# A change to a kernel

A Trainium2 kernel in Tile. Each change is traced through the code before it is run; then its result is given, and at the end why.

## The inputs

From the reference program:

~~~python
D_MODEL = 1024
BATCH = 1
SEQ = 256
DEPTH = 2
CHUNK = 64
N_MIXERS = 2
N_ATTN_LAYERS = (DEPTH + 1) // 2
N_REC_LAYERS = DEPTH // 2
N_HEADS = 16
HEAD_DIM = D_MODEL // N_HEADS
LEFT_CHUNKS = 8
BAND_CHUNKS = LEFT_CHUNKS + 1
BAND = BAND_CHUNKS * CHUNK
MAX_REL_DIST = 128
N_REL = 2 * MAX_REL_DIST + 1
NEG_INF = -1e30
D_RNN = D_MODEL
N_RG_BLOCKS = 8
RG_BLOCK = D_RNN // N_RG_BLOCKS
CONV_WIDTH = 4
RG_C = 8.0
D_FF = 4 * D_MODEL
RMS_EPS = 1e-6
DEPTH_2 = 1
HEAD_DIM_2 = 64
ATTN_WIDTH = D_MODEL // 2
N_ATTN_HEADS = ATTN_WIDTH // HEAD_DIM_2
N_KV_HEADS = 2
KV_WIDTH = N_KV_HEADS * HEAD_DIM_2
WINDOW = 128
BLOCK = 128
ROPE_THETA = 500000.0
ROTARY_DIM = HEAD_DIM_2 // 4
POOL_WINDOWS = (2, 4, 8, 16)
N_POOL_GROUPS = len(POOL_WINDOWS)
POOL_WIDTH = D_MODEL // 2
POOL_GROUP_WIDTH = POOL_WIDTH // N_POOL_GROUPS
MIX_WIDTH = ATTN_WIDTH + POOL_WIDTH
IN_WIDTH = ATTN_WIDTH + 2 * KV_WIDTH + POOL_WIDTH
D_FF_2 = 2816
EPS = 1e-6
_drawn_inputs = setup_inputs
def setup_inputs(seed=0):
    out = dict(first_inputs(seed))
    for name, value in second_inputs(seed + 1).items():
        if name != "x":
            out[name + "_2"] = value
    return out
def setup_inputs(seed=0):
    import zlib
    import numpy as np
    out = dict(_drawn_inputs(seed))
    spreads = {}
    factors = {'rec_b_ga': 28.226,
     'rec_b_gx': 8.0,
     'rec_b_o': 4.418,
     'sink_logits_2': 30.501,
     'ffn2_norm_2': 3.067}
    for name, (base, spread) in spreads.items():
        noise = np.random.default_rng([zlib.crc32(name.encode()), seed]).standard_normal(out[name].shape)
        drawn = base * np.exp(spread * noise) if base else spread * noise
        out[name] = jnp.asarray(drawn.astype(out[name].dtype))
    for name, factor in factors.items():
        out[name] = (out[name] * factor).astype(out[name].dtype)
    return out
~~~

## The kernel

This version passes the check below. Parts that the changes do not touch are left out, as marked.

~~~python
from collections import deque
from contextlib import ExitStack, contextmanager, nullcontext
import concourse.bass as bass
import concourse.tile as tile
from concourse import mybir
from concourse._compat import with_exitstack
from concourse.masks import make_identity
F32 = mybir.dt.float32
F32R = mybir.dt.float32r
AF = mybir.ActivationFunctionType
ALU = mybir.AluOpType
P = 128
T = 256
D = 1024
KD = D // P
EPS = 1e-6
NEG = -1e30
MOST = 3.0e38
NFF = 32
NFF2 = 22
URGENT = 1000
WHOLE = slice(0, 512)
HALVES = slice(0, 256), slice(256, 512)
AHEAD = 3
AFTER = ((3, 4), (4, 6))
TAIL = 5
T_N = (5, 6)
PARKED = {4: 0, 8: 1, 12: 2, 20: 3}
C_BIN, C_CW, C_CB, C_BGA, C_BGX, C_AP, C_PS = 0, 16, 48, 56, 64, 72, 80
N_COL = 84
R_MIX0, R_MLP0, R_MIX1, R_MLP1, R_FIN, R_FFN1, R_MIX2, R_FFN2, R_FIN2, R_BO = range(10)
def flat(ap):
    return ap.rearrange("p t n -> p (t n)")
def blk(x, n):
    return x[:, n * T : (n + 1) * T]
def run(gen):
    for _ in gen:
        pass
def weave(gen, n, side, late=0):
    done = 0
    for i, _ in enumerate(gen):
        upto = min(len(side), max(i + 1 - late, 0) * len(side) // n)
        while done < upto:
            side[done]()
            done += 1
    for f in side[done:]:
        f()
def rest():
    pass
class Core:
    def __init__(self, ctx, tc, a):
        self.tc = tc
        self.nc = nc = tc.nc
        self.a = a
        def pool(name, bufs, **kw):
            return ctx.enter_context(tc.tile_pool(name=name, bufs=bufs, **kw))
        self.const = pool("const", 1)
        self.raw = pool("raw", 4)
# ... lines 59 to 67 left out
        self.ps = pool("ps", 8, space=bass.MemoryType.PSUM)
        self.ident = self.const.tile([P, P], F32, name="ident")
        make_identity(nc, self.ident)
        self.mhalf = self.const.tile([P, 1], F32, name="mhalf")
        nc.vector.memset(self.mhalf, -0.5)
        self.h = [self.const.tile([P, D], F32, name=f"h{t}") for t in range(2)]
        self.plan, self.at, self.loaded, self.fetched = [], {}, 0, 0
        self.high, self.low, self.held, self.hold = {}, {}, deque(), False
        self.side, self.step = deque(), 0
        self.primed, self.home, self.limit, self.gate = [], {}, None, None
    def psum(self, name):
        return self.ps.tile([P, 512], F32, tag="ps", name=name)
    def slot(self, name):
        return self.big.tile([P, 2048], F32, tag="big", name=name)
    def split(self, hi, lo, src):
        high = self.nc.scalar.activation(hi, src, AF.Copy).ins
        return high, self.rest(lo, src, hi)
    def rest(self, lo, src, hi):
        return self.nc.vector.tensor_tensor(
            out=lo, in0=src, in1=hi.bitcast(F32), op=ALU.subtract
        ).ins
    def planned(self, name, src, n=1024):
        for i in range(src.shape[0]):
            self.at[name, i] = len(self.plan)
            self.plan.append((name, i, src[i], n))
    def load(self, upto):
        while self.loaded < min(len(self.plan), upto, self.limit or upto):
            nm, j, src, n = self.plan[self.loaded]
            if (nm, j) in self.high:
                self.loaded += 1
                continue
            self.fetch(self.loaded + 1)
            raw = self.home.pop((nm, j))
            hi = self.wh.tile([P, 1024], F32R, tag="wh", name=f"wh_{nm}_{j}")
            self.nc.scalar.activation(hi[:, :n], raw[:, :n], AF.Copy)
            self.high[nm, j] = hi
            self.held.append((nm, j, n, raw, hi))
            if not self.hold:
                self.lows()
            self.loaded += 1
    def park(self, name, i):
        src = self.plan[self.at[name, i]][2]
        raw = self.raw.tile([P, 1024], F32, tag="raw", name=f"raw_{name}_{i}")
        self.fed = self.nc.sync.dma_start(raw, src).ins
        both = self.big.tile([P, 2048], F32R, tag="big", name=f"wp_{name}_{i}")
        hi, lo = both[:, :1024], both[:, 1024:]
        self.split(hi, lo, raw)
        self.high[name, i], self.low[name, i] = hi, lo
    def fetch(self, upto):
        for i in range(max(self.loaded, self.fetched), upto):
            nm, j, src, n = self.plan[i]
            raw = self.raw.tile([P, 1024], F32, tag="raw", name=f"raw_{nm}_{j}")
            self.fed = self.nc.sync.dma_start(raw[:, :n], src).ins
            self.home[nm, j] = raw
            self.fetched = i + 1
    def lows(self, n=None):
        while self.held and n != 0:
            n = n and n - 1
            nm, j, n, raw, hi = self.held.popleft()
            lo = self.wl.tile([P, 1024], F32R, tag="wl", name=f"wl_{nm}_{j}")
            self.rest(lo[:, :n], raw[:, :n], hi[:, :n])
            self.low[nm, j] = lo
    def weights(self, name, i, low=False):
        self.load(self.at[name, i] + (1 if self.hold else 1 + AHEAD))
        if low and (name, i) not in self.low:
            self.lows()
        return (self.low if low else self.high)[name, i]
    def approach(self, name, i):
        self.end = self.at[name, i] + 1
        while self.end < len(self.plan) and self.plan[self.end][:2] in self.high:
            self.end += 1
        self.fetch(self.end + 2)
        with self.tc.issue_after(self.gate) if self.gate is not None else nullcontext():
            self.load(self.end + 2)
        self.hold, self.gate = True, None
    def nearer(self, n):
        with self.tc.issue_after(self.squared):
            self.load(self.end + n)
    def release(self):
        if self.hold:
            self.hold = False
            with self.behind():
                self.lows()
    @contextmanager
    def behind(self):
        with self.tc.issue_after(self.turned[0]), self.tc.issue_after(self.turned[1]):
            yield
    def urgent(self):
        return self.tc.high_priority(offset=URGENT)
    def first(self, f):
        with self.urgent():
            f()
    def prime(self, func, after=None):
        o = self.sm.tile([P, 1], F32, tag="prime", name=f"prime_{len(self.primed)}")
        self.primed.append(func)
        with self.tc.issue_after(after) if after is not None else nullcontext():
            self.nc.scalar.activation(o, self.mhalf, func)
    def gain(self, row, name):
        t = self.gb.tile([P, D], F32, tag="gb", name=name)
        with self.tc.issue_after(self.fed):
            self.nc.sync.dma_start(t, self.a["rows"][row : row + 1, :].to_broadcast([P, D]))
        return [t[:, n * 512 : (n + 1) * 512] for n in range(2)]
    def spread(self, row, name):
        nc = self.nc
        one = self.const.tile([1, P], F32, name="one")
        nc.vector.memset(one, 1.0)
        t = self.gb.tile([P, D], F32, tag="gb", name=f"row_{name}")
        nc.sync.dma_start(t[0:1, :], self.a["rows"][row : row + 1, :])
        out = []
        for n in range(2):
            out.append(self.psum(f"{name}_{n}"))
            nc.tensor.matmul(out[n], one, t[0:1, n * 512 : (n + 1) * 512], start=True, stop=True)
        return out
    def b_gen(self, xt, blocks, evac, fill=0, mid=(), late=(3, 4), whole=None):
        nc = self.nc
        def high(ps, chunk, fb, j, t=None):
            hi = self.weights(chunk[0], 2 * chunk[1] + j).rearrange("p (k n) -> p k n", n=256)
            for kk in range(4):
                k = 4 * j + kk
                if t is None:
                    o, x = ps, xt[:, k].rearrange("p t s n -> p (t s n)")
                else:
                    o, x = ps[:, t * T : (t + 1) * T], xt[:, k, t].rearrange("p s n -> p (s n)")
                nc.tensor.matmul(
                    o, hi[:, kk, fb * P : (fb + 1) * P], x, start=k == 0 and t != 1, stop=False
                )
        def low(ps, chunk, fb, j):
            lo = self.weights(chunk[0], 2 * chunk[1] + j, True).rearrange("p (k n) -> p k n", n=256)
            o = ps.rearrange("p (t s n) -> p t s n", t=2, s=2)[:, :, 0, :]
            for kk in range(4):
                k = 4 * j + kk
                nc.tensor.matmul(
                    o, lo[:, kk, fb * P : (fb + 1) * P], xt[:, k, :, 0, :], start=False, stop=k == KD - 1
                )
        def summed(ps, chunk, fb, j):
            hi, lo = (
                self.weights(chunk[0], 2 * chunk[1] + j, low).rearrange("p (k n) -> p k n", n=256)
                for low in (False, True)
            )
            for kk in range(4):
                k = 4 * j + kk
                for w, part in ((hi, 0), (hi, 1), (lo, 0)):
                    nc.tensor.matmul(
                        ps, w[:, kk, fb * P : (fb + 1) * P], xt[:, k, :, part, :],
                        start=k == 0 and w is hi and not part, stop=k == KD - 1 and w is lo,
                    )
        def done(chunk, fb, ps):
            evac(chunk[0], chunk[2] + fb, ps.rearrange("p (t s n) -> p t s n", t=2, s=2))
        mid = list(mid)
        first = [(c, fb) for c in blocks[:fill] for fb in range(2)]
        acc = []
        for i, (c, fb) in enumerate(first):
# ... lines 220 to 233 left out
        for i, ((c, fb), ps) in enumerate(zip(first, acc)):
# ... lines 235 to 266 left out
    def join(self, out, ps, name, bias=None, scale=1.0):
        nc = self.nc
        tb = self.tmp.tile([P, 2, P], F32, tag="tb", name=f"tb_{name}")
        if bias is None:
            nc.scalar.activation(tb, ps[:, :, 1, :], AF.Copy, scale=scale)
        else:
            nc.scalar.activation(tb, ps[:, :, 1, :], AF.Identity, bias=bias)
        if scale == 1.0:
            nc.vector.tensor_tensor(out=out, in0=ps[:, :, 0, :], in1=tb, op=ALU.add)
        else:
            nc.vector.scalar_tensor_tensor(
                out=out, in0=ps[:, :, 0, :], scalar=scale, in1=tb, op0=ALU.mult, op1=ALU.add
            )
    def stationary(self, name, src):
        parts = {}
        def chunk(i):
            if i not in parts:
                hl = [
                    self.lhs.tile([P, 512], F32R, tag=f"l{s}", name=f"l{s}_{name}_{i}") for s in range(2)
                ]
                with self.urgent():
                    self.split(hl[0], hl[1], src(i))
                parts[i] = hl
            return parts[i]
        def lhs(k, t, s):
            return chunk(k // 2)[s][:, (k % 2) * T + t * P : (k % 2) * T + (t + 1) * P]
        return lhs
    def a_gen(self, name, nk, lhs, evac, head=0, mid=(), tail=4, hook=(), late=0, half=False):
        nc = self.nc
        acc = {}
        def bank(t, n):
            if (t, n) not in acc:
                acc[t, n] = self.psum(f"a_{name}_{t}{n}")
            return acc[t, n]
        def high(k, t, n, part):
            w = self.weights(name, k)[:, n * 512 : (n + 1) * 512]
            nc.tensor.matmul(bank(t, n), lhs(k, t, part), w, start=k == 0 and not part, stop=False)
        def low(k, t, n):
            w = self.weights(name, k, True)[:, n * 512 : (n + 1) * 512]
            nc.tensor.matmul(bank(t, n), lhs(k, t, 0), w, start=False, stop=k == nk - 1)
        def mm(k, t, n):
            high(k, t, n, 0)
            high(k, t, n, 1)
            low(k, t, n)
        mid, hook = list(mid), list(hook)
        for t in range(2 if head else 0):
            for k in range(head):
                for part in range(2):
                    for n in range(2):
                        high(k, t, n, part)
                for n in range(2 if k else 0):
                    low(k - 1, t, n)
                if t == 0 and k >= head - 2 and mid:
                    mid.pop(0)()
                yield
            for n in range(2):
                low(head - 1, t, n)
        for f in mid:
            f()
        for k in range(head, nk - tail):
            for t in range(2):
                for n in range(2):
                    mm(k, t, n)
                yield
        normed = bool(hook)
        if normed:
            self.approach(name, nk - 1)
        for t in range(2):
            for n in range(2):
                for i, k in enumerate(range(nk - tail, nk)):
                    mm(k, t, n)
                    if t == 1 and n == 1 and i >= late and hook:
                        hook.pop(0)()
                        if not hook:
                            with self.urgent(), self.behind():
                                evac(1, 0, bank(1, 0), WHOLE)
                    if k == nk - 1 and not (hook and t and not n):
                        with self.urgent():
                            for cc in HALVES if half and t and n else (WHOLE,):
                                evac(t, n, bank(t, n)[:, cc], cc)
                        if normed:
                            self.nearer(AFTER[t][n])
                    yield
    def later(self, delay, f):
        self.side.append((self.step + delay, f))
    def stepped(self, gen):
        for _ in gen:
            self.step += 1
            while self.side and self.side[0][0] <= self.step:
                self.side.popleft()[1]()
            yield
    def flush(self):
        while self.side:
            self.side.popleft()[1]()
class Norm:
    def __init__(self, c, row, name, scale=None, spread=False):
        self.c, self.name, self.scale = c, name, scale
        self.g = (c.spread if spread else c.gain)(row, f"g_{name}")
        self.sums, self.hn = {}, {}
        self.x = None
    def evac(self, t, n, ps, cc=WHOLE):
        c, nc = self.c, self.c.nc
        h = self.part(c.h[t], n, cc)
        if self.scale is None:
            nc.vector.tensor_tensor(out=h, in0=ps, in1=h, op=ALU.add)
        else:
            nc.vector.scalar_tensor_tensor(
                out=h, in0=ps, scalar=self.scale, in1=h, op0=ALU.mult, op1=ALU.add
            )
        self.stat(t, n, cc)
        if n == 1 and cc.stop == 512:
            self.finish(t)
    def part(self, x, n, cc=WHOLE):
        return x[:, n * 512 + cc.start : n * 512 + cc.stop]
    def token(self, t):
        if t not in self.hn:
            self.hn[t] = self.c.tok.tile([P, D], F32, tag="hn", name=f"hn_{self.name}{t}")
        return self.hn[t]
    def stat(self, t, n, cc=WHOLE):
        self.square(t, self.part(self.c.h[t], n, cc), self.part(self.token(t), n, cc))
    def square(self, t, x, junk, i=0):
        c = self.c
        parts = self.sums.setdefault((t, i), [])
        ss = c.sm.tile([P, 1], F32, tag=f"ss{i}", name=f"ss{i}_{self.name}{t}_{len(parts)}", bufs=6)
        c.squared = c.nc.scalar.activation(
            junk, x, AF.Square, scale=1.0 / 32.0, accum_out=ss
        ).ins
        parts.append(ss)
    def sum(self, t, i=0, least=EPS):
        c = self.c
        parts = self.sums.pop((t, i))
        v = c.sm.tile([P, 1], F32, tag=f"v{i}", name=f"v{i}_{self.name}{t}")
        c.nc.vector.scalar_tensor_tensor(
            out=v, in0=parts[0], scalar=least, in1=parts[1], op0=ALU.add, op1=ALU.add
        )
        for ss in parts[2:]:
            c.nc.vector.tensor_tensor(out=v, in0=v, in1=ss, op=ALU.add)
        return v
    def power(self, v, name):
        r = self.c.sm.tile([P, 1], F32, tag="r", name=f"r_{name}")
        self.c.nc.gpsimd.tensor_tensor(out=r, in0=v, in1=self.c.mhalf, op=ALU.pow)
        return r
    def finish(self, t):
        r = self.power(self.sum(t), f"{self.name}{t}")
        for n in range(2):
            self.c.nc.vector.scalar_tensor_tensor(
                out=self.part(self.hn[t], n), in0=self.part(self.c.h[t], n), scalar=r, in1=self.g[n],
                op0=ALU.mult, op1=ALU.mult,
            )
    def turned(self, t):
        def half(n):
            c = self.c
            if self.x is None:
                self.x = c.xt.tile([P, KD, 2, 2, P], F32R, tag="xt", name=f"xt_{self.name}")
            ps = c.psum(f"tr_{self.name}{t}_{n}")
            for i in range(4):
                c.nc.tensor.transpose(
                    ps[:, i * P : (i + 1) * P], self.hn[t][:, n * 512 + i * P : n * 512 + (i + 1) * P],
                    c.ident,
                )
            k = slice(4 * n, 4 * n + 4)
            with c.urgent():
                c.turned = c.split(
                    self.x[:, k, t, 0, :], self.x[:, k, t, 1, :], ps.rearrange("p (k n) -> p k n", n=P)
                )
        return [lambda: half(0), lambda: half(1)]
class Norm2(Norm):
    def __init__(self, c, row, row2, name):
        super().__init__(c, row, name)
        self.g2 = c.gain(row2, f"g2_{name}")
        self.r = {}
    def evac(self, t, n, ps, cc=WHOLE):
        c, nc = self.c, self.c.nc
        h, hn = (self.part(x, n, cc) for x in (c.h[t], self.token(t)))
        nc.vector.tensor_tensor(out=hn, in0=ps, in1=h, op=ALU.add)
        nc.vector.tensor_tensor(out=h, in0=hn, in1=self.g[n][:, cc], op=ALU.mult)
        for i, src in enumerate((hn, h)):
            junk = c.tmp.tile([P, 512], F32, tag="s", name=f"junk{i}_{self.name}{t}{n}{cc.start}", bufs=4)
            self.square(t, src, junk[:, cc], i)
        if n == 1 and cc.stop == 512:
            self.finish(t)
    def finish(self, t):
        c, nc = self.c, self.c.nc
        v, u = self.sum(t), self.sum(t, 1, 0.0)
        w = c.sm.tile([P, 1], F32, tag="w", name=f"w_{self.name}{t}")
        nc.vector.scalar_tensor_tensor(out=w, in0=v, scalar=EPS, in1=u, op0=ALU.mult, op1=ALU.add)
        r12 = self.power(w, f"{self.name}{t}_2")
        self.r[t] = self.power(v, f"{self.name}{t}")
        for n in range(2):
            nc.vector.scalar_tensor_tensor(
                out=self.part(self.hn[t], n), in0=self.part(c.h[t], n), scalar=r12, in1=self.g2[n],
                op0=ALU.mult, op1=ALU.mult,
            )
    def turned(self, t):
        first, second = super().turned(t)
        def after():
            second()
            with self.c.behind():
                for u in range(2):
                    self.c.nc.scalar.activation(self.c.h[u], self.c.h[u], AF.Copy, scale=self.r[u])
        return [first, after if t else second]
class Last(Norm):
    def __init__(self, c, row, name, out, scale):
        super().__init__(c, row, name, scale)
        self.out = out
    def stat(self, t, n, cc=WHOLE):
        c, nc = self.c, self.c.nc
        h = self.part(c.h[t], n, cc)
        junk = c.tmp.tile([P, 512], F32, tag="s", name=f"junk_{self.name}{t}{n}{cc.start}", bufs=4)
        if t and n and cc.start:
            parts = self.sums[t, 0]
            ss = c.sm.tile([P, 1], F32, tag="ss0", name=f"ss0_{self.name}_last", bufs=6)
# ... lines 479 to 487 left out
    def gained(self, t, n):
        self.c.nc.vector.tensor_tensor(
            out=self.part(self.token(t), n), in0=self.part(self.c.h[t], n), in1=self.g[n], op=ALU.mult
        )
    def finish(self, t):
        nc = self.c.nc
        r = self.power(self.sum(t), f"{self.name}{t}")
        if t:
            self.gained(t, 1)
        for n in (1, 0):
            hn = self.part(self.hn[t], n)
            if n:
                nc.vector.tensor_scalar_mul(hn, hn, r)
            else:
                nc.scalar.activation(hn, hn, AF.Copy, scale=r)
            nc.sync.dma_start(self.out[0, t * P : (t + 1) * P, n * 512 : (n + 1) * 512], hn)
@with_exitstack
def forward(ctx: ExitStack, tc, a, out):
    nc = tc.nc
    c = Core(ctx, tc, a)
    ctx.enter_context(tc.manual_schedule(engines={mybir.EngineType.PE}))
    def fetch(t):
        for n in range(2):
            cc = slice(n * 512, (n + 1) * 512)
            nc.sync.dma_start(c.h[t][:, cc], a["x"][0, t * P : (t + 1) * P, cc])
    norm = Norm(c, R_MIX0, "mix0", spread=True)
    fetch(0)
    c.planned("v", a["w_v"])
    with c.urgent():
        for n in range(2):
            norm.stat(0, n)
        norm.finish(0)
    c.hold = True
    c.load(1)
    for i, f in enumerate(norm.turned(0)):
        f()
        with c.behind():
            if not i:
                c.lows()
            else:
                c.hold = False
            c.load(2 + i)
            if not i:
                fetch(1)
    with c.urgent(), c.behind():
        for n in range(2):
            norm.stat(1, n)
# ... lines 535 to 539 left out
    def mlp_plan(i):
        c.planned(f"m{i}", a["w_m1"][i])
        c.planned(f"n{i}", a["w_m2"][i])
    def ffn_plan(i):
        for j in range(NFF2 // 2):
            c.planned(f"g{i}_{j}", a[f"w_g{i}"][2 * j : 2 * j + 2])
            c.planned(f"u{i}_{j}", a[f"w_u{i}"][2 * j : 2 * j + 2])
        c.planned(f"d{i}", a[f"w_d{i}"])
# ... lines 548 to 552 left out
    for half in range(2):
        c.planned(f"i{half}", a["w_qkv2"][4 * half : 4 * half + 4], 768)
        c.planned(f"p{half}", a["w_pc"][2 * half : 2 * half + 2])
    c.planned("mo", a["w_mo"])
    ffn_plan(2)
    cols = c.const.tile([P, N_COL], F32, name="cols")
    norm = attention(c, norm, cols)
    norm = mlp(c, 0, norm, lambda: Norm(c, R_MIX1, "mix1"))
    norm = recurrent(c, norm, cols)
    norm = mlp(c, 1, norm, lambda: Norm2(c, R_FIN, R_FFN1, "ffn1"))
    norm = ffn(c, 1, norm, lambda: Norm(c, R_MIX2, "mix2", 0.5))
    norm = mixer(c, norm, cols)
    ffn(c, 2, norm, lambda: Last(c, R_FIN2, "fin2", out, 0.5))
def attention(c, norm, cols):
    nc, a = c.nc, c.a
    xt = norm.x
    vt = c.slot("vt")
    def evac_v(t, n, ps, cc):
        nc.scalar.activation(vt[:, t * D + n * 512 : t * D + (n + 1) * 512], ps, AF.Copy)
    run(c.a_gen(
        "v", KD, lambda k, t, s: xt[:, k, t, s, :], evac_v, head=5, mid=norm.turned(1), tail=3,
    ))
    qt, kt, ot = c.slot("qt"), c.slot("kt"), c.slot("ot")
    bias = [c.slot(f"bias{i}") for i in range(2)]
    for i in range(2):
        nc.sync.dma_start(bias[i], a["bias"][i])
        nc.gpsimd.memset(bias[i].rearrange("p (h u) -> p h u", u=T)[0:64, :, 192:256], NEG)
    def evac(name, f, ps):
        dst = blk(qt if name[0] == "q" else kt, f)
        with c.urgent():
            c.join(
                dst.rearrange("p (t n) -> p t n", n=P), ps, f"{name}_{f}",
                scale=0.125 if name[0] == "q" else 1.0,
            )
    state = {}
    def scores(f):
        ps = [c.psum(f"s_{f}_{e}") for e in range(2)]
        for t in (1, 0):
            for e in range(2):
                p0 = e * 64
                q, k = blk(qt, f)[p0 : p0 + 64, :], blk(kt, f)[p0 : p0 + 64, :]
                nc.tensor.matmul(
                    ps[e][:, t * 128 : t * 256 + 128], q[:, t * 128 : (t + 1) * 128],
                    k[:, 0 : (t + 1) * 128], start=True, stop=True,
                )
        for e in range(2):
            hd = 2 * f + e
            b = blk(bias[hd // 8], hd % 8)
            s = c.tmp.tile([P, 512], F32, tag="s", name=f"sc_{hd}", bufs=4)
            nm, sums, rc = (c.sm.tile([P, 2], F32, tag=f"a{i}", name=f"a{i}_{hd}") for i in range(3))
            parts = ((0, slice(0, 128), b[:, 128:256]), (1, slice(128, 384), b))
            for t, cc, bb in parts:
                nc.vector.tensor_tensor_reduce(
                    out=s[:, cc], in0=ps[e][:, cc], in1=bb, scale=-1.0, scalar=MOST,
                    op0=ALU.add, op1=ALU.min, accum_out=nm[:, t : t + 1],
                )
            for t, cc, bb in parts:
                nc.scalar.activation(
                    s[:, cc], s[:, cc], AF.Exp, bias=nm[:, t : t + 1], scale=-1.0,
                    accum_out=sums[:, t : t + 1],
                )
            nc.vector.reciprocal(out=rc, in_=sums)
            for t, cc, bb in parts:
                nc.vector.tensor_scalar_mul(s[:, cc], s[:, cc], rc[:, t : t + 1])
            state["s", hd] = s
    def turn(hd):
        s = state.pop(("s", hd))
        pp = c.psum(f"pt_{hd}")
        for i in range(3):
            cc = slice(i * P, (i + 1) * P)
            nc.tensor.transpose(pp[:, cc], s[:, cc], c.ident)
        pt = c.tmp.tile([P, 512], F32, tag="pt", name=f"pts_{hd}", bufs=2)
        c.last = c.gate = nc.scalar.activation(pt[:, 0:384], pp[:, 0:384], AF.Copy).ins
        state["pt", hd] = pt
    def apply(f):
        oc = c.psum(f"o_{f}")
        for t in range(2):
            for e in range(2):
                hd = 2 * f + e
                pt = state["pt", hd]
                nc.tensor.matmul(
                    oc[e * 64 : (e + 1) * 64, t * 128 : 256], vt[:, t * D + hd * 64 : t * D + (hd + 1) * 64],
                    pt[:, t * 256 : t * 128 + 256], start=t == 0, stop=t == 1,
                )
        nc.scalar.activation(blk(ot, f), oc[:, 0:256], AF.Copy)
    def pairs(first, last):
        side = []
        for i in range(first, last):
            if i < 8:
                side.append(lambda i=i: scores(i))
            else:
                side.append(rest)
            if 0 <= i - 2 < 8:
                side.append(lambda i=i: apply(i - 2))
            if 0 <= i - 1 < 8:
                side.append(lambda i=i: turn(2 * i - 2))
                side.append(lambda i=i: turn(2 * i - 1))
        return [lambda f=f: c.first(f) for f in side]
    for j in range(4):
        gen = c.b_gen(xt, [(f"q{j}", 0, 2 * j), (f"k{j}", 0, 2 * j)], evac)
        weave(gen, 8, pairs(2 * j - 2, 2 * j) if j else [], late=1)
        if not j:
            nc.sync.dma_start(cols, a["cols"])
            decay(c, cols)
    norm = Norm(c, R_MLP0, "mlp0")
    gen = c.a_gen(
        "ao", KD, c.stationary("ao", lambda i: ot[:, i * 512 : (i + 1) * 512]), norm.evac,
        hook=norm.turned(0),
    )
    weave(gen, 7, pairs(6, 10))
    return norm
def mlp(c, layer, norm, following):
    nc = c.nc
    z = [c.slot(f"z{layer}_{i}") for i in range(NFF // 8)]
    c.prime((AF.Sigmoid, AF.Silu)[layer], c.last)
    def evac(name, f, ps):
        s = c.tmp.tile([P, 2, P], F32, tag="e0", name=f"s_m{layer}_{f}")
        c.join(s, ps, f"m{layer}_{f}")
        nc.vector.scalar_tensor_tensor(
            out=blk(z[f // 8], f % 8), in0=flat(s), scalar=0.0, in1=flat(s), op0=ALU.max, op1=ALU.mult
        )
    blocks = [(f"m{layer}", i, 2 * i) for i in range(NFF // 2)]
    run(c.b_gen(norm.x, blocks, evac, fill=3, mid=norm.turned(1)))
    norm = following()
    lhs = c.stationary(f"n{layer}", lambda i: z[i // 4][:, (i % 4) * 512 : (i % 4 + 1) * 512])
    gen = c.a_gen(f"n{layer}", NFF, lhs, norm.evac, hook=norm.turned(0), late=1 if layer else 0, tail=T_N[layer])
    for step, _ in enumerate(gen):
        if not layer and step % 2 and step // 2 in PARKED:
            c.park("r", PARKED[step // 2])
    return norm
def decay(c, cols):
    nc = c.nc
    p = cols[:, C_AP : C_AP + 8]
    ab, e, z, z2, poly, coef = (c.const.tile([P, 8], F32, name=f"sp{i}") for i in range(6))
    nc.scalar.activation(ab, p, AF.Abs)
    nc.scalar.activation(e, ab, AF.Exp, scale=-1.0)
    nc.vector.tensor_scalar_add(z, e, 2.0)
    nc.vector.reciprocal(out=z, in_=z)
    nc.vector.tensor_tensor(out=z, in0=z, in1=e, op=ALU.mult)
    nc.vector.tensor_tensor(out=z2, in0=z, in1=z, op=ALU.mult)
    nc.vector.memset(poly, 1.0 / 19.0)
    for n in range(17, 0, -2):
        nc.vector.tensor_tensor(out=poly, in0=poly, in1=z2, op=ALU.mult)
        nc.vector.tensor_scalar_add(poly, poly, 1.0 / n)
    nc.vector.tensor_tensor(out=poly, in0=poly, in1=z, op=ALU.mult)
    nc.vector.tensor_scalar(out=ab, in0=p, scalar1=-1.0, scalar2=0.0, op0=ALU.mult, op1=ALU.max)
    nc.vector.scalar_tensor_tensor(out=poly, in0=poly, scalar=2.0, in1=ab, op0=ALU.mult, op1=ALU.add)
    nc.vector.tensor_scalar_mul(coef, poly, -8.0)
    nc.vector.tensor_scalar_mul(e, poly, -4.0)
    c.coef, c.halved = coef, e
def recurrent(c, norm, cols):
# ... lines 704 to 706 left out
    bo = c.gain(R_BO, "b_o")
    last = {}
    def col(i, n):
        return cols[:, i + n : i + n + 1]
    def act(out, in_, func, after=None, **kw):
        if after is None:
            last[func] = nc.scalar.activation(out, in_, func, **kw).ins
        else:
            with c.tc.issue_after(last[after]):
                last[func] = nc.scalar.activation(out, in_, func, **kw).ins
    def gates(n):
        for i, (dst, cb) in enumerate(((rr, C_BGA), (ig, C_BGX))):
            gp = c.psum(f"g{i}_{n}")
            w = gw[:, (i * 8 + n) * P : (i * 8 + n + 1) * P]
            nc.tensor.matmul(gp[:, 0:T], w, blk(xc, n), start=True, stop=True)
            act(blk(dst, n), gp[:, 0:T], AF.Sigmoid, bias=col(cb, n))
        act(blk(th, n), blk(rr, n), AF.Tanh, scale=c.halved[:, n : n + 1])
        nc.gpsimd.tensor_tensor(out=blk(ig, n), in0=blk(ig, n), in1=blk(xc, n), op=ALU.mult)
        if n == 7:
            scans()
    def scans():
        for n in range(4):
            q = slice(n * 512, (n + 1) * 512)
            act(th[:, q], th[:, q], AF.Sqrt, after=AF.Tanh, scale=-1.0)
            nc.vector.tensor_tensor(out=ig[:, q], in0=ig[:, q], in1=th[:, q], op=ALU.mult)
        for n in range(8):
            act(blk(rr, n), blk(rr, n), AF.Exp, after=AF.Sqrt, scale=c.coef[:, n : n + 1])
            if n % 2:
                q = slice((n - 1) * T, (n + 1) * T)
# ... lines 736 to 740 left out
    def evac(name, n, ps):
        if n >= 8:
            nc.scalar.activation(blk(yy, n - 8), ps, AF.Identity, bias=col(C_BIN, n))
            return
        xp = c.tmp.tile([P, 3 + T], F32, tag="e0", name=f"xp_{n}")
        nc.gpsimd.memset(xp[:, 0:3], 0.0)
        if n >= 6:
            nc.scalar.activation(xp[:, 3:], ps, AF.Identity, bias=col(C_BIN, n))
        else:
            c.join(xp[:, 3:].rearrange("p (t n) -> p t n", n=P), ps, f"x{n}", bias=col(C_BIN, n))
        x = blk(xc, n)
        nc.scalar.activation(x, xp[:, 0:T], AF.Identity, scale=col(C_CW, n), bias=col(C_CB, n))
        for tap in range(1, 4):
            nc.vector.scalar_tensor_tensor(
                out=x, in0=xp[:, tap : tap + T], scalar=col(C_CW + 8 * tap, n), in1=x,
                op0=ALU.mult, op1=ALU.add,
            )
        c.later((8, 8, 8, 8, 6, 6, 3, 3)[n], lambda: c.first(lambda: gates(n)))
# ... lines 759 to 775 left out
def ffn(c, which, norm, following):
# ... lines 777 to 779 left out
    def evac(name, f, ps):
        s = c.tmp.tile([P, 2, P], F32, tag="e0", name=f"s_{name}_{f}")
        c.join(s, ps, f"{name}_{f}")
        if name[0] == "g":
            gates[f] = c.tmp.tile([P, 512], F32, tag="pt", name=f"sg_{name}_{f}", bufs=2)[:, 0:T]
            c.last = nc.scalar.activation(gates[f], flat(s), AF.Silu).ins
        else:
            nc.vector.tensor_tensor(
                out=blk(z[f // 8], f % 8), in0=flat(s), in1=gates.pop(f), op=ALU.mult
            )
    blocks = [(f"{gu}{which}_{i}", 0, 2 * i) for i in range(NFF2 // 2) for gu in "gu"]
    run(c.b_gen(norm.x, blocks, evac, fill=3, mid=norm.turned(1), late=(4, 4) if which == 1 else (3, 4)))
    norm = following()
    if which == 1:
        c.prime(AF.Exp, c.last)
    lhs = c.stationary(f"d{which}", lambda i: z[i // 4][:, (i % 4) * 512 : (i % 4 + 1) * 512])
    hook = [] if isinstance(norm, Last) else norm.turned(0)
    run(c.a_gen(f"d{which}", NFF2, lhs, norm.evac, hook=hook, tail=TAIL if hook else 4, half=not hook))
    return norm
def mixer(c, norm, cols):
    nc, a = c.nc, c.a
    xt = norm.x
    rope = c.const.tile([P, 2, 2, 16], F32, name="rope")
    nc.sync.dma_start(rope, a["rope"])
    sink = c.const.tile([P, 8], F32, name="sink")
    nc.sync.dma_start(sink, a["sink"][0:1, :].to_broadcast([P, 8]))
    less = c.const.tile([P, 8], F32, name="less")
    with c.tc.issue_after(c.squared):
        nc.vector.tensor_scalar_mul(less, sink, -1.0)
    pm, pools, mix, ro, rot = (c.slot(f"mix{i}") for i in range(5))
    nc.sync.dma_start(pm, a["pm"])
    nc.sync.dma_start(pools[:, 1024:1536], a["pw"])
    pt, pw = pools[:, 0:1024], pools[:, 1024:1536]
    qr, kr, vt = ro[:, 0:1024], ro[:, 1024:1280], ro[:, 1280:1536]
    mask = pools[:, 1536:2048].rearrange("p (t n) -> p t n", n=T)
# ... lines 815 to 823 left out
    acc = {}
    def qkv(k, t, low=None, ns=(0, 1)):
        for n in ns:
            cc = slice(512 * n, 512 + 256 * n)
            if (t, n) not in acc:
                acc[t, n] = c.psum(f"qk_{t}{n}")
            product(acc[t, n][:, : cc.stop - cc.start], k, t, (f"i{k // 4}", k % 4, cc), low)
    def pooled(k, t, low=None):
        if (t, 2) not in acc:
            acc[t, 2] = c.psum(f"pc_{t}")
        cc = slice((k % 2) * 512, (k % 2 + 1) * 512)
        product(acc[t, 2], k, t, (f"p{k // 4}", k % 4 // 2, cc), low)
    def product(o, k, t, piece, low):
        name, i, cc = piece
        if not low:
            hi = c.weights(name, i)[:, cc]
            nc.tensor.matmul(o, xt[:, k, t, 0, :], hi, start=k == 0, stop=False)
            nc.tensor.matmul(o, xt[:, k, t, 1, :], hi, start=False, stop=False)
        if low is not False:
            lo = c.weights(name, i, True)[:, cc]
            nc.tensor.matmul(o, xt[:, k, t, 0, :], lo, start=False, stop=k == KD - 1)
    def rotate(t):
        qk = acc[t, 0], acc[t, 1]
        tq = rot[:, t * 640 : (t + 1) * 640].rearrange("p (h d) -> p h d", d=64)
        nc.scalar.activation(
            tq[:, 0:8, :].rearrange("p (j g) d -> p g j d", g=2),
            qk[0].rearrange("p (g j d) -> p g j d", g=2, d=64), AF.Copy, scale=0.125,
        )
        c.rotated = nc.scalar.activation(flat(tq[:, 8:10, :]), qk[1][:, 0:128], AF.Copy).ins
        nc.vector.tensor_copy(vt[:, t * P : (t + 1) * P], qk[1][:, 128:256])
        cos = rope[:, t, 0:1, :].to_broadcast([P, 10, 16])
        sa = c.tmp.tile([P, 10, 16], F32, tag="ra", name=f"ra_{t}", bufs=1)
        sb = c.tmp.tile([P, 10, 16], F32, tag="rb", name=f"rb_{t}", bufs=1)
        nc.vector.tensor_tensor(out=sa, in0=tq[:, :, 0:16], in1=cos, op=ALU.mult)
        for o, i in ((0, 8), (8, 0)):
            nc.vector.tensor_tensor(
                out=sb[:, :, o : o + 8], in0=tq[:, :, i : i + 8],
                in1=rope[:, t, 1:2, o : o + 8].to_broadcast([P, 10, 8]), op=ALU.mult,
            )
        nc.vector.tensor_tensor(out=tq[:, :, 0:16], in0=sa, in1=sb, op=ALU.add)
        return tq
    def turn_qk(t, tq):
        ps, pk = c.psum(f"qt2_{t}"), c.psum(f"kt2_{t}")
        nc.tensor.transpose(pk[:, 0:P], flat(tq[:, 8:10, :]), c.ident)
        for j in range(4):
            nc.tensor.transpose(
                ps[:, j * P : (j + 1) * P], flat(tq[:, 2 * j : 2 * j + 2, :]), c.ident
            )
        nc.vector.tensor_copy(kr[:, t * P : (t + 1) * P], pk[:, 0:P])
        return nc.vector.tensor_copy(
            qr.rearrange("p (j s) -> p j s", s=T)[:, :, t * P : (t + 1) * P],
            ps.rearrange("p (j n) -> p j n", n=P),
        ).ins
    mid = norm.turned(1)
    for t in range(2):
        for k in range(4):
            qkv(k, t, False)
        for k in range(4):
            pooled(k, t, False)
            if t == 0 and k < 2:
                mid.pop(0)()
    c.release()
    for t in range(2):
        for k in range(4):
            qkv(k, t, True)
            pooled(k, t, True)
    c.limit = c.at["mo", 0]
    tq, turned = [], []
    for t in range(2):
        for n in range(2):
            for k in range(4, 8):
                qkv(k, t, ns=(n,))
        with c.urgent():
            tq.append(rotate(t))
    c.load(c.limit)
    c.fetch(c.limit + 4)
    for t in range(2):
        with c.urgent():
            turned.append(turn_qk(t, tq[t]))
        for k in range(4, 8):
            pooled(k, t)
        with c.urgent():
            nc.scalar.activation(pt[:, t * 512 : (t + 1) * 512], acc[t, 2], AF.Copy)
    c.limit, c.hold = None, True
    with c.tc.issue_after(c.rotated):
        c.load(c.at["mo", 0] + 4)
    c.hold = False
    with c.tc.issue_after(turned[1]):
        c.lows(2)
    def pool_gen():
        dd = {}
        def mean(g):
            ps = c.psum(f"pd_{g}")
            for t, out, start, stop in (
                (1, slice(120, T), True, False), (0, slice(120, 136), False, True), (0, slice(0, 120), True, True),
            ):
                nc.tensor.matmul(
                    ps[:, out], pt[:, t * 512 + g * P : t * 512 + (g + 1) * P],
                    blk(pm, g * 2 + t)[:, out], start=start, stop=stop,
                )
            dd[g] = c.tmp.tile([P, T], F32, tag="e0", name=f"pdd_{g}")
            with c.urgent():
                nc.vector.tensor_copy(dd[g], ps[:, 0:T])
        def mixed(g):
            py = c.psum(f"py_{g}")
            nc.tensor.matmul(py[:, 0:T], pw[:, g * P : (g + 1) * P], dd.pop(g), start=True, stop=True)
            nc.scalar.activation(
                blk(mix, 4 + g), py[:, 0:T], AF.Copy, scale=cols[:, C_PS + g : C_PS + g + 1]
            )
        for g in range(5):
            if g < 4:
                mean(g)
            if g:
                mixed(g - 1)
            yield
    state = {}
    def scores(j):
        ps = [c.psum(f"s2_{j}_{e}") for e in range(2)]
        for t in range(2):
            for e in range(2):
                q, k = blk(qr, j)[e * 64 : (e + 1) * 64, :], kr[e * 64 : (e + 1) * 64, :]
                nc.tensor.matmul(
                    ps[e][:, t * T : (t + 1) * T], q[:, t * P : (t + 1) * P], k, start=True, stop=True
                )
        for e in range(2):
            hd = j + 4 * e
            s = c.tmp.tile([P, 2, T], F32, tag="s", name=f"s2s_{hd}", bufs=4)
            nm, sums, es, rc = (
                c.sm.tile([P, 2], F32, tag=f"a{i}", name=f"m{i}_{hd}") for i in range(4)
            )
            for t in range(2):
                nc.vector.tensor_tensor_reduce(
                    out=s[:, t, :], in0=ps[e][:, t * T : (t + 1) * T], in1=mask[:, t, :], scale=-1.0,
                    scalar=less[:, hd : hd + 1], op0=ALU.add, op1=ALU.min, accum_out=nm[:, t : t + 1],
                )
            for t in range(2):
                nc.scalar.activation(
                    s[:, t, :], s[:, t, :], AF.Exp, bias=nm[:, t : t + 1], scale=-1.0,
                    accum_out=sums[:, t : t + 1],
                )
            nc.scalar.activation(es, nm, AF.Exp, bias=sink[:, hd : hd + 1])
            nc.vector.tensor_tensor(out=rc, in0=sums, in1=es, op=ALU.add)
            nc.vector.reciprocal(out=rc, in_=rc)
            for t in range(2):
                nc.vector.tensor_scalar_mul(s[:, t, :], s[:, t, :], rc[:, t : t + 1])
            state["s", hd] = s
    def turn(hd):
        s = state.pop(("s", hd))
        pp = c.psum(f"p2_{hd}")
        for kt in range(2):
            for t in range(2):
                nc.tensor.transpose(
                    pp[:, (2 * kt + t) * P : (2 * kt + t + 1) * P], s[:, t, kt * P : (kt + 1) * P], c.ident
                )
        pts = c.tmp.tile([P, 2, T], F32, tag="pt", name=f"pt2_{hd}", bufs=2)
        c.last = c.gate = nc.scalar.activation(pts, pp.rearrange("p (t n) -> p t n", n=T), AF.Copy).ins
        state["pt", hd] = pts
    def apply(j):
        oc = c.psum(f"o2_{j}")
        for kt in range(2):
            for e in range(2):
                nc.tensor.matmul(
                    oc[e * 64 : (e + 1) * 64, 0:T], vt[:, kt * P + e * 64 : kt * P + (e + 1) * 64],
                    state["pt", j + 4 * e][:, kt, :], start=kt == 0, stop=kt == 1,
                )
        nc.scalar.activation(blk(mix, j), oc[:, 0:T], AF.Copy)
    c.first(lambda: scores(0))
    c.lows()
    side = [lambda: scores(1), rest, rest, rest, rest, rest]
    for i in range(4):
        side += [lambda i=i: turn(i), lambda i=i: turn(i + 4)]
        side += [lambda i=i: scores(i + 2)] if i < 2 else [rest]
        side += [lambda i=i: apply(i)]
    norm = Norm(c, R_FFN2, "ffn2")
    lhs = c.stationary("mo", lambda i: mix[:, (i + 2) % 4 * 512 : ((i + 2) % 4 + 1) * 512])
    def both():
        yield from pool_gen()
        yield from c.a_gen("mo", KD, lhs, norm.evac, hook=norm.turned(0))
    weave(both(), 12, [lambda f=f: c.first(f) for f in side])
    c.prime(AF.Silu, c.last)
    return norm
def pool_matrix():
    import numpy as np
    m = np.zeros((4, T, T), np.float32)
    for gi, w in enumerate((2, 4, 8, 16)):
        half = w // 2
        for t in range(T):
            for lo, hi in ((t - half, t + half - 1), (t - half + 1, t + half)):
                lo, hi = max(lo, 0), min(hi + 1, T)
                m[gi, lo:hi, t] += np.float32(0.5) / np.float32(hi - lo)
            m[gi, t, t] -= 1
    return m
def rope_tables():
    import numpy as np
    f = np.float32
    inv = f(500000.0) ** (-np.arange(0, 16, 2, dtype=f) / f(16))
    ang = np.arange(T, dtype=f)[:, None] * inv.astype(f)[None, :]
    cos, sin = np.cos(ang).astype(f), np.sin(ang).astype(f)
    both = np.stack([np.concatenate([cos, cos], 1), np.concatenate([-sin, sin], 1)], 1)
    return both.reshape(2, P, 2, 16).transpose(1, 0, 2, 3)
def toeplitz(rel):
    import numpy as np
    b = np.concatenate([np.repeat(rel[:, 256:257], 127, axis=1), rel[:, :0:-1]], axis=1)
    w = np.lib.stride_tricks.sliding_window_view(b, T, axis=1)[:, ::-1]
    return w.reshape(2, 8, P, T).transpose(0, 2, 1, 3).reshape(2, P, 2048)
def laid_out(i):
    import numpy as np
    def stationary(w):
        f = w.shape[1]
        v = w.reshape(2, 4, P, f // 256, 256).transpose(3, 0, 2, 1, 4)
        return v.reshape(f // 128, P, 1024)
    def moving(w):
        return w.reshape(-1, P, w.shape[1])
    def feat(v):
        return v.reshape(-1, P).T
# ... lines 1039 to 1042 left out
    out = {
        "x": i["x"],
        "rows": np.concatenate([
            i["norm_mix"][0:1], i["norm_mlp"][0:1], i["norm_mix"][1:2], i["norm_mlp"][1:2],
            i["norm_final"][None], i["ffn1_norm_2"], i["mix_norm_2"], i["ffn2_norm_2"],
            i["final_norm_2"][None], i["rec_b_o"],
        ]),
        "cols": np.concatenate(
            [feat(i["rec_b_in"][0])]
            + [feat(i["rec_conv_w"][0, j]) for j in range(4)]
            + [feat(i["rec_conv_b"][0]), i["rec_b_ga"][0].T, i["rec_b_gx"][0].T]
            + [feat(i["rec_a_param"][0]), feat(i["pool_scale_2"][0])], axis=1,
        ),
        "bias": toeplitz(i["attn_rel_bias"][0]),
        "w_qk": stationary(qkv[:, :2048]),
        "w_v": moving(qkv[:, 2048:]),
# ... lines 1059 to 1069 left out
        ])),
        "sink": i["sink_logits_2"],
        "pw": i["pool_w_2"][0].transpose(1, 0, 2).reshape(P, 512),
        "pm": pool_matrix().reshape(4, 2, P, T).transpose(2, 0, 1, 3).reshape(P, 2048),
# ... lines 1074 to 1080 left out
def kernel(**inputs):
    import numpy as np
    import concourse.bacc as bacc
    from concourse.bass_utils import run_bass_kernel_spmd
    nc = bacc.Bacc("TRN2", target_bir_lowering=False, num_devices=1)
    arrays, aps = {}, {}
    for name, v in laid_out({k: np.asarray(v) for k, v in inputs.items()}).items():
        arrays[f"in_{name}_dram"] = v
        aps[name] = nc.dram_tensor(
            f"in_{name}_dram", v.shape, mybir.dt.from_np(v.dtype), kind="ExternalInput"
        ).ap()
    out = nc.dram_tensor("out_0_dram", (1, T, D), F32, kind="ExternalOutput").ap()
# ... lines 1093 to 1097 left out
~~~

## The check

Each version is built for the chip and then run in the instruction-level simulator with its race detector on. The run must end, and the outputs must be finite and agree with the reference within bounds. A version can fail by a data race, a semaphore race, a deadlock, NaN or inf, wrong values, a read of memory that it has not written, or a refusal by the build. The simulator fills memory that was never written with NaN and refuses most reads of bytes that still belong to an earlier tile. Tile gives a tile its slot at its first write; tiles of one tag take their slots in the order in which the code first writes them, while other ready work may be reordered; a deadlock over slots is found when the kernel is built. The race detector takes semaphore waits and drains, with what follows from them, as order. Queue order serves between TensorE's matmuls and transposes, except in the row-tile case below; on another engine it does not order a compute instruction's write after an earlier compute instruction's read, whatever the distance. It also counts as data races, when nothing orders them, two engines on one PSUM bank and 32-partition quadrant, reads included; two matmuls from different row tiles of one tiling mode into one bank and quadrant; and two Pool instructions in which different Q7 cores both read or both write the same 16 partitions, the cores being counted from each operand's start partition. A wait on an engine's compute instruction covers its earlier compute instructions. Most reads of SBUF or PSUM bytes last written under another tensor's name are refused, padding included.

## Change 1, to the kernel above

~~~diff
--- before.py
+++ after.py
@@ -36,10 +36,10 @@
 def run(gen):
     for _ in gen:
         pass
-def weave(gen, n, side, late=0):
+def weave(gen, n, side):
     done = 0
     for i, _ in enumerate(gen):
-        upto = min(len(side), max(i + 1 - late, 0) * len(side) // n)
+        upto = min(len(side), (i + 1) * len(side) // n)
         while done < upto:
             side[done]()
             done += 1
@@ -120,17 +120,16 @@
             self.fed = self.nc.sync.dma_start(raw[:, :n], src).ins
             self.home[nm, j] = raw
             self.fetched = i + 1
-    def lows(self, n=None):
-        while self.held and n != 0:
-            n = n and n - 1
+    def lows(self, most=None):
+        for _ in range(len(self.held) if most is None else min(most, len(self.held))):
             nm, j, n, raw, hi = self.held.popleft()
             lo = self.wl.tile([P, 1024], F32R, tag="wl", name=f"wl_{nm}_{j}")
             self.rest(lo[:, :n], raw[:, :n], hi[:, :n])
             self.low[nm, j] = lo
     def weights(self, name, i, low=False):
         self.load(self.at[name, i] + (1 if self.hold else 1 + AHEAD))
-        if low and (name, i) not in self.low:
-            self.lows()
+        while low and (name, i) not in self.low:
+            self.lows(1)
         return (self.low if low else self.high)[name, i]
     def approach(self, name, i):
         self.end = self.at[name, i] + 1
@@ -579,11 +578,9 @@
         nc.gpsimd.memset(bias[i].rearrange("p (h u) -> p h u", u=T)[0:64, :, 192:256], NEG)
     def evac(name, f, ps):
         dst = blk(qt if name[0] == "q" else kt, f)
-        with c.urgent():
-            c.join(
-                dst.rearrange("p (t n) -> p t n", n=P), ps, f"{name}_{f}",
-                scale=0.125 if name[0] == "q" else 1.0,
-            )
+        c.join(
+            dst.rearrange("p (t n) -> p t n", n=P), ps, f"{name}_{f}", scale=0.125 if name[0] == "q" else 1.0
+        )
     state = {}
     def scores(f):
         ps = [c.psum(f"s_{f}_{e}") for e in range(2)]
@@ -622,7 +619,7 @@
             cc = slice(i * P, (i + 1) * P)
             nc.tensor.transpose(pp[:, cc], s[:, cc], c.ident)
         pt = c.tmp.tile([P, 512], F32, tag="pt", name=f"pts_{hd}", bufs=2)
-        c.last = c.gate = nc.scalar.activation(pt[:, 0:384], pp[:, 0:384], AF.Copy).ins
+        c.last = nc.scalar.activation(pt[:, 0:384], pp[:, 0:384], AF.Copy).ins
         state["pt", hd] = pt
     def apply(f):
         oc = c.psum(f"o_{f}")
@@ -650,7 +647,7 @@
         return [lambda f=f: c.first(f) for f in side]
     for j in range(4):
         gen = c.b_gen(xt, [(f"q{j}", 0, 2 * j), (f"k{j}", 0, 2 * j)], evac)
-        weave(gen, 8, pairs(2 * j - 2, 2 * j) if j else [], late=1)
+        weave(gen, 8, pairs(2 * j - 2, 2 * j) if j else [])
         if not j:
             nc.sync.dma_start(cols, a["cols"])
             decay(c, cols)
@@ -860,7 +857,7 @@
                 out=sb[:, :, o : o + 8], in0=tq[:, :, i : i + 8],
                 in1=rope[:, t, 1:2, o : o + 8].to_broadcast([P, 10, 8]), op=ALU.mult,
             )
-        nc.vector.tensor_tensor(out=tq[:, :, 0:16], in0=sa, in1=sb, op=ALU.add)
+        c.spun = nc.vector.tensor_tensor(out=tq[:, :, 0:16], in0=sa, in1=sb, op=ALU.add).ins
         return tq
     def turn_qk(t, tq):
         ps, pk = c.psum(f"qt2_{t}"), c.psum(f"kt2_{t}")
@@ -907,7 +904,8 @@
     c.limit, c.hold = None, True
     with c.tc.issue_after(c.rotated):
         c.load(c.at["mo", 0] + 4)
-    c.hold = False
+    with c.tc.issue_after(c.spun):
+        c.lows(1)
     with c.tc.issue_after(turned[1]):
         c.lows(2)
     def pool_gen():
@@ -927,9 +925,10 @@
         def mixed(g):
             py = c.psum(f"py_{g}")
             nc.tensor.matmul(py[:, 0:T], pw[:, g * P : (g + 1) * P], dd.pop(g), start=True, stop=True)
-            nc.scalar.activation(
-                blk(mix, 4 + g), py[:, 0:T], AF.Copy, scale=cols[:, C_PS + g : C_PS + g + 1]
-            )
+            with c.urgent():
+                nc.scalar.activation(
+                    blk(mix, 4 + g), py[:, 0:T], AF.Copy, scale=cols[:, C_PS + g : C_PS + g + 1]
+                )
         for g in range(5):
             if g < 4:
                 mean(g)
@@ -961,7 +960,7 @@
                     s[:, t, :], s[:, t, :], AF.Exp, bias=nm[:, t : t + 1], scale=-1.0,
                     accum_out=sums[:, t : t + 1],
                 )
-            nc.scalar.activation(es, nm, AF.Exp, bias=sink[:, hd : hd + 1])
+            c.weighed = nc.scalar.activation(es, nm, AF.Exp, bias=sink[:, hd : hd + 1]).ins
             nc.vector.tensor_tensor(out=rc, in0=sums, in1=es, op=ALU.add)
             nc.vector.reciprocal(out=rc, in_=rc)
             for t in range(2):
@@ -988,18 +987,35 @@
                 )
         nc.scalar.activation(blk(mix, j), oc[:, 0:T], AF.Copy)
     c.first(lambda: scores(0))
-    c.lows()
-    side = [lambda: scores(1), rest, rest, rest, rest, rest]
-    for i in range(4):
-        side += [lambda i=i: turn(i), lambda i=i: turn(i + 4)]
-        side += [lambda i=i: scores(i + 2)] if i < 2 else [rest]
-        side += [lambda i=i: apply(i)]
+    at = c.at["mo", 0]
+    def more(n):
+        c.fetch(at + n)
+        with c.tc.issue_after(c.weighed):
+            c.load(at + n)
+    first = c.first
+    after = (
+        lambda: first(lambda: scores(1)),
+        rest,
+        rest,
+        lambda: first(lambda: turn(0)),
+        lambda: more(5),
+        lambda: (first(lambda: turn(4)), c.lows(1)),
+        lambda: (first(lambda: (scores(2), apply(0))), more(6)),
+        lambda: first(lambda: turn(1)),
+        lambda: (first(lambda: (turn(5), scores(3))), more(7)),
+        lambda: (first(lambda: (apply(1), turn(2))), c.lows(1)),
+        lambda: (first(lambda: turn(6)), more(8)),
+        lambda: (first(lambda: (apply(2), turn(3))), c.lows(1)),
+        lambda: (first(lambda: (turn(7), apply(3))), c.lows(), setattr(c, "hold", False)),
+    )
     norm = Norm(c, R_FFN2, "ffn2")
     lhs = c.stationary("mo", lambda i: mix[:, (i + 2) % 4 * 512 : ((i + 2) % 4 + 1) * 512])
     def both():
         yield from pool_gen()
         yield from c.a_gen("mo", KD, lhs, norm.evac, hook=norm.turned(0))
-    weave(both(), 12, [lambda f=f: c.first(f) for f in side])
+    for i, _ in enumerate(both()):
+        if i < len(after):
+            after[i]()
     c.prime(AF.Silu, c.last)
     return norm
 def pool_matrix():
~~~

### Trace

1. The hunks in order.
 - `weave` loses `late`.
 - `lows(most)` bounds its count, and `weights` loops `lows(1)`. Both touch tags `raw`, `wl`.
 - The attention `evac` drops `urgent` (tag `tb`, PSUM evacuation).
 - The attention `turn` no longer sets `c.gate`.
 - The attention `weave` call drops `late=1`.
 - `rotate` records `c.spun` (Vector). `hold` stays True after the `mo` load, and `lows(1)` is placed after `c.spun`.
 - `mixed` gains `urgent` (PSUM to `mix`).
 - `scores` records `c.weighed` (Scalar).
 - The mixer's weave becomes a 13-entry table `after` with `more(n)` (tags `raw`, `wh`, `wl`, `s`, `pt`, `ps`).

2. `weave`, new form: `upto = min(len(side), (i + 1) * len(side) // n)`. For j=1 the side list is scores(0), scores(1), turn(0), turn(1). With n=8, trip i=0 gives 4//8 = 0, i=1 gives 1, and i=7 gives 4. Could scores(0) run before `qt`, `kt` blocks 0 and 1 exist? Those come from `q0` and `k0` in the j=0 generator, which is exhausted first. For j=3, `pairs(4, 6)` needs blocks 4 and 5 from j=2. The shift moves work only within a generator producing later blocks. Dependencies are tracked on the tiles, so nothing is read early.

3. Attention tags under the shift. The list order is unchanged: scores(i), apply(i-2), turn(2i-2), turn(2i-1). Tag `s` (4) holds two pairs, and turns free the older pair before the next scores. Tag `pt` (2) is freed by apply(i-2) before the two turns. The b_gen body is partly left out, so its live banks cannot be counted. removed Losing `urgent` on `join` changes priority only.

4. `lows`. The old loop rebound `n` by `nm, j, n, raw, hi = ...`, so old `lows(2)` drained everything with size 1024 as the count. The new count is real. `range(len(self.held))` is fixed at entry and each trip pops once, so no empty pop occurs. Could `while low and (name, i) not in self.low` spin for ever during the build? `self.load(at + 1)` runs first, so the piece is in `high`. It came either through `load`, which appends to `held`, or through `park`, which sets `low` too. Popping `held` sets `low`. The loop therefore ends.

5. Does partial draining elsewhere strand `raw` (4 slots)? Where `hold` is False, `load` calls `lows()` and drains all. Where it is True, after `approach`, the pieces beyond `end + 2` wait until `release` calls the unbounded `lows()`. `nearer(6)` leaves end+2 to end+5 held, which is four raws. The release point in b_gen is left out. In the mixer `c.release()` precedes the first low request. Printed lines show no stranded raw.

6. The gate. `approach` uses `self.gate if self.gate is not None else nullcontext()`. `__init__` sets None, so `ao` loads ungated, and the edge removed was ordering only. Data and slot waits remain with Tile. The mixer's `turn` still sets the gate, and turn(7) in entry 12 precedes `approach`.

7. `c.spun`, `c.rotated`, `turned[1]`. `issue_after` acts on instructions on the same engine: `lows` emits Vector subtracts, and `spun` and `turned[1]` are Vector. `more` fetches outside the block and inside emits only Scalar copies, because `hold` is True; `weighed` is Scalar. `scores(0)` runs before `more` can be called, so the name exists. An edge cycle would need rotate, `turn_qk` or scores to depend on the `mo` pieces placed after them; none does.

8. Held pieces by hand. `c.load(at + 4)` with `hold` True makes mo0..mo3 held, with four raws. `lows(1)` takes mo0, then `lows(2)` takes mo1 and mo2. Left: mo3.
 The generator yields 5 times in `pool_gen` (indices 0–4). The body of `a_gen`, k=0..3 by t=0..1, yields at 5–12. That gives 13, matching the table.
 - Entry 4 `more(5)`: mo4's raw reuses a finished slot. Held: mo3, mo4.
 - Entry 5 (k0,t0): mo3 lowered.
 - Entry 6: mo5 fetched into the slot mo1 gave up.
 - Entry 8 (k1,t1): mo6 into mo2's slot. Held: 4, 5, 6.
 - Entry 9: mo4 lowered.
 - Entry 10: mo7 into mo3's slot, whose low was entry 5.
 - Entry 11: mo5. Entry 12: mo6, mo7, and `hold` False.
 No fetch needs a raw whose subtract is written later.

9. Does a product ask early? k=3 first runs after entry 10, and mo3's low was entry 5. k=4 runs after entry 12, with every low ready. `weights` under `hold` loads `at+1` only, and mo4 to mo7 are already loaded.

10. `wh` and `wl` counts are left out. The mixer's first half uses six high pieces for t=0 and again for t=1, and the same for six lows, so at least six of each exist. With six `wh`: p1's two plus mo0–3 is six; mo4 and mo5 take p1's slots after `pooled`; mo6 takes mo0's, done at k0,t1 (index 6) before entry 8; mo7 takes mo1's, done at index 8 before entry 10. For `wl`, mo4 and mo5 take p1's slots, mo6 and mo7 follow mo0 and mo1. `approach` adds two more in slots of mo2 and mo3, whose use has ended.

11. Tags `s` and `pt` in the table. scores(0) and scores(1) fill `s` with heads 0, 4, 1, 5. turn(0) is entry 3 and turn(4) entry 5, before scores(2) in entry 6. turn(1) is entry 7, and turn(5) precedes scores(3) in entry 8. For `pt`: turns 0 and 4, apply(0) in entry 6, then turn(1), turn(5); apply(1) then turn(2) in entry 9; turn(6); apply(2) then turn(3) in entry 11; turn(7), apply(3). Two slots always suffice, and every state key exists before use.

12. Who writes `mix` before `mo` reads it? `(i + 2) % 4` gives chunks 0 and 1 blocks 4–7, written by `mixed(0..3)` by yield 4. Chunks 2 and 3 read blocks 0–3, first at k=4, after apply(3) in entry 12. No unwritten block is read.

13. PSUM: `mo` holds four banks from index 6 on. The largest addition, in entries 6 and 8, is three banks (two score banks and one apply or turn bank), seven of eight; even a wait would be on an evacuation already written. The full-bank tiles keep accumulation groups apart, which matters because the Trainium skill says a group-opening matmul clears the written bits of its whole bank over the quadrants it writes.

14. Weighing: no fault was met. The riskiest access is the fetch of mo7 in entry 10 into mo3's raw, closed by `c.lows(1)` in entry 5; next is chunk 3 of `mix`, closed by `apply(3)` in entry 12. Remaining doubt lies in unseen b_gen and pool sizes. The forecast is a pass.

Verdict before the run: it passes the check (chance of passing: 88 in 100).

### Result

The version passed the check.

## Why change 1 passed

A near version deadlocked:

~~~text
DeadlockException: Deadlock detected!
Tile raw_g2_1_0_8181 (needed by I-8182, InstDMACopy from kernel.py::120) is waiting for a slot of tag 'raw' of pool 'raw' (bufs=4); all of that tag's slots are held by raw_g2_0_0_8068, raw_g2_0_1_8070, raw_u2_0_0_8100, raw_u2_0_1_8125.
If the tiles on a line above must be live at the same time, raise bufs= for their tag or give some of them another tag.
  line 1109, in kernel: with tile.TileContext(nc) as tc:
~~~

From that version to this one:

~~~diff
--- before.py
+++ after.py
@@ -908,5 +908,5 @@
         c.lows(1)
     with c.tc.issue_after(turned[1]):
-        c.lows(3)
+        c.lows(2)
     def pool_gen():
         dd = {}
@@ -1007,5 +1007,5 @@
         lambda: (first(lambda: turn(6)), more(8)),
         lambda: (first(lambda: (apply(2), turn(3))), c.lows(1)),
-        lambda: (first(lambda: (turn(7), apply(3))), c.lows()),
+        lambda: (first(lambda: (turn(7), apply(3))), c.lows(), setattr(c, "hold", False)),
     )
     norm = Norm(c, R_FFN2, "ffn2")
~~~

The deciding place is the handover from `mo` to the next layer, where tag `raw` has four slots. The change removes `c.hold = False` after the `mo` load and restores it in the last table entry by `setattr(c, "hold", False)`. That entry runs after the last yield before `approach`.

With `hold` False, `self.load(self.end + 2)` in `approach` calls `lows()` for g2_0_0 and g2_0_1, so their raws become free. Only then does `approach` set `hold` True. `self.nearer(AFTER[t][n])` reaches `end + 6`, leaving u2_0_0, u2_0_1, g2_1_0 and g2_1_1 held: four raws for four slots.

The near version lacks the `setattr`. Its other difference, `c.lows(3)` for `c.lows(2)`, only lowers mo3 to mo6 earlier: `c.lows()` in the last entry leaves `held` empty in both versions. `approach` then starts with `hold` True, so g2_0_0 and g2_0_1 stay in `held`; `nearer(3)` and `nearer(4)` add u2_0_0 and u2_0_1. `nearer(6)` asks for a fifth raw, g2_1_0, while the subtracts that would free a slot are written later. The message names those four holders and that waiter.

The rule, that a raw is free only after its low part is written, comes from the code; `bufs=4` from the code and the message. The build found the deadlock, so nothing reached a chip.

The trace in hindsight. The forecast was right. Step 8 decided it, by recording "`hold` False" at entry 12, with step 5's count "four raws" after `nearer(6)`. Step 5 silently needs `hold` False when `approach` begins, and the two were never joined: without that flag the count is six raws for four slots. Step 14 ranked the mo7 fetch as riskiest instead of this handover.

Steps 3, 5 and 10 rested partly on left-out lines: `b_gen`, the release point, and the `wh` and `wl` counts. Step 10 derived at least six of each but did not follow `nearer`'s further `wh` pieces. The pass settles these for the build and simulator; it settles nothing about the chip.

To carry over. When a change moves the line that clears a deferral flag such as `hold`, follow the flag into the next function that loads under it, and count the undrained `raw` tiles there against the tag's slots.
